# A change to a kernel

A Trainium2 kernel in raw Bass. Each change is traced through the code before it is run; then its result is given, and at the end why.

## The inputs

From the reference program:

~~~python
D_MODEL = 1024
BATCH = 1
SEQ = 4096
DEPTH = 1
DEC_BATCH = 1
DEC_SEQ = 64
PAST_LEN = 512
CHUNK = 64
GROUP_W = D_MODEL // 4
D_MIX = 4 * GROUP_W
N_SPLITS = 11
IN_COLS = N_SPLITS * GROUP_W
CONV_A_W = 3
CONV_B_W = 31
POOL_WINDOWS = (2, 4, 8, 16)
POOL_GROUPS = len(POOL_WINDOWS)
POOL_CH = GROUP_W // POOL_GROUPS
POOL_HIST = max(POOL_WINDOWS) - 1
N_MEM = 256
MEM_HEADS = 4
MEM_HEAD_DIM = GROUP_W // MEM_HEADS
EPS = 1e-6
kernel_name = 'hymba_conv_pool_memory_streaming_encoder'
_drawn_inputs = setup_inputs
def setup_inputs(seed: int = 0) -> dict:
    key = jax.random.key(seed)
    ks = jax.random.split(key, 24)
    f = jnp.float32
    nrm = lambda k, shape, scale: jax.random.normal(k, shape, f) * scale
    return {
        'x_prompt': nrm(ks[0], (BATCH, SEQ, D_MODEL), 1.0),
        'x_sample': nrm(ks[1], (DEC_BATCH, DEC_SEQ, D_MODEL), 1.0),
        'mem_prompt': nrm(ks[2], (BATCH, N_MEM, D_MODEL), 1.0),
        'state_conv_a': nrm(ks[3], (DEPTH, DEC_BATCH, CONV_A_W - 1, GROUP_W), 1.0),
        'state_conv_b': nrm(ks[4], (DEPTH, DEC_BATCH, CONV_B_W - 1, GROUP_W), 1.0),
        'state_pool': nrm(ks[5], (DEPTH, DEC_BATCH, POOL_HIST, GROUP_W), 1.0),
        'cache_mem_k': nrm(ks[6], (DEPTH, DEC_BATCH, N_MEM, MEM_HEADS, MEM_HEAD_DIM), 1.0),
        'cache_mem_v': nrm(ks[7], (DEPTH, DEC_BATCH, N_MEM, MEM_HEADS, MEM_HEAD_DIM), 1.0),
        'norm_g': 1.0 + nrm(ks[8], (DEPTH, D_MODEL), 0.05),
        'w_in': nrm(ks[9], (DEPTH, D_MODEL, IN_COLS), D_MODEL ** -0.5),
        'conv_a_w': nrm(ks[10], (DEPTH, CONV_A_W, GROUP_W), CONV_A_W ** -0.5),
        'conv_b_w': nrm(ks[11], (DEPTH, CONV_B_W, GROUP_W), CONV_B_W ** -0.5),
        'conv_b_bias': nrm(ks[12], (DEPTH, GROUP_W), 0.02),
        'ln_b_g': 1.0 + nrm(ks[13], (DEPTH, GROUP_W), 0.05),
        'ln_b_b': nrm(ks[14], (DEPTH, GROUP_W), 0.02),
        'pool_w': nrm(ks[15], (DEPTH, POOL_GROUPS, POOL_CH, POOL_CH), POOL_CH ** -0.5),
        'pool_bias': nrm(ks[16], (DEPTH, GROUP_W), 0.02),
        'pool_scale': 1.0 + nrm(ks[17], (DEPTH, GROUP_W), 0.1),
        'mem_norm_g': 1.0 + nrm(ks[18], (DEPTH, D_MODEL), 0.05),
        'w_mem_k': nrm(ks[19], (DEPTH, D_MODEL, GROUP_W), D_MODEL ** -0.5),
        'w_mem_v': nrm(ks[20], (DEPTH, D_MODEL, GROUP_W), D_MODEL ** -0.5),
        'w_out': nrm(ks[21], (DEPTH, D_MIX, D_MODEL), D_MIX ** -0.5),
        'final_norm_g': 1.0 + nrm(ks[22], (D_MODEL,), 0.05),
    }
def setup_inputs(seed=0):
    import zlib
    import numpy as np
    out = dict(_drawn_inputs(seed))
    spreads = {}
    factors = {'state_pool': 2.917,
     'conv_b_bias': 8.0,
     'ln_b_g': 5.349,
     'ln_b_b': 21.346,
     'pool_bias': 8.0,
     'state_conv_a': 2.729,
     'cache_mem_k': 3.6,
     'cache_mem_v': 2.778,
     'pool_scale': 3.488}
    for name, (base, spread) in spreads.items():
        noise = np.random.default_rng([zlib.crc32(name.encode()), seed]).standard_normal(out[name].shape)
        drawn = base * np.exp(spread * noise) if base else spread * noise
        out[name] = __import__('jax').numpy.asarray(drawn.astype(out[name].dtype))
    for name, factor in factors.items():
        out[name] = (out[name] * factor).astype(out[name].dtype)
    return out
~~~

## The kernel

This version passes the check below. Parts that the changes do not touch are left out, as marked.

~~~python
from contextlib import ExitStack
import concourse.bass as bass
from concourse import mybir
F32 = mybir.dt.float32
F32R = mybir.dt.float32r
F16 = mybir.dt.float16
BF16 = mybir.dt.bfloat16
I32 = mybir.dt.int32
ACT = mybir.ActivationFunctionType
ALU = mybir.AluOpType
AX = mybir.AxisListType
P = 128
D = 1024
KT = D // P
GW = 256
# ... lines 16 to 18 left out
SEQ, SAMPLE = 4096, 64
N = 256
CHUNKS = SEQ // N
LAST = CHUNKS - 1
TA, TB, HP = 3, 31, 15
HA, HB = TA - 1, TB - 1
HEADS, HD, NMEM = 4, 64, 256
PAIRS, MT = HEADS // 2, NMEM // P
WINDOWS = (2, 4, 8, 16)
EPS = 1e-6
HALF = 512
SPLIT = {"a_b": 0, "a_c": 1, "a_x": 2, "a_g": 3, "b_v": 4, "b_a": 5, "b_g": 6, "c_u": 7, "c_g": 8,
# ... lines 31 to 44 stand in the diff
PIECES = 2 * KT
# ... lines 46 to 51 left out
RSQRT = 4 + 2 * NEWTON
# ... lines 53 to 59 stand in the diff
                    final_norm_g, y_prompt, y_sample, new_a_p, new_b_p, new_c_p, new_k, new_v,
                    new_a_s, new_b_s, new_c_s):
    ctx = ExitStack()
    with ctx:
        def sb(name, shape, dt=F32):
            return ctx.enter_context(nc.sbuf_tensor(name, shape, dt))
        def sem(name):
            return ctx.enter_context(nc.semaphore(name))
# ... lines 68 to 73 left out
        h_hi = sb("h_hi", [P, KT, N], F16)
        h_lo = sb("h_lo", [P, KT, N], F16)
        y_hi = sb("y_hi", [P, KT, N], F32R)
        y_lo = sb("y_lo", [P, KT, N], F32R)
        xb = sb("xb", [P, D])
        ob = sb("ob", [P, 2, D])
# ... lines 80 to 97 left out
        sa = sb("sa", [P, CT, S2 + N])
# ... lines 99 to 104 stand in the diff
        pw_hi = sb("pw_hi", [P, CT, P], F32R)
        pw_lo = sb("pw_lo", [P, CT, P], F32R)
# ... lines 107 to 112 stand in the diff
        ones = sb("ones", [P, P])
# ... lines 114 to 129 left out
        U = [ctx.enter_context(nc.psum_tensor(f"u{b}", [P, HALF], F32)) for b in range(3)]
        sps = ctx.enter_context(nc.psum_tensor("sps", [P, 2, HALF], F32))
        qps = ctx.enter_context(nc.psum_tensor("qps", [P, 2, HALF], F32))
# ... lines 133 to 137 left out
            def at(self, i, k):
                return i * self.per + k
        def signal(name, per=1):
            return Signal(name, per)
        def needed(value):
            return type(value) is not int or value > 0
# ... lines 144 to 152 left out
        mn_hi, mn_lo, kw_hi, kw_lo, kvp, kv_ok, kv_in, ktp, kt_h, kt_l, v_h, v_l = (
            signal(n) for n in ("mn_hi", "mn_lo", "kw_hi", "kw_lo", "kvp", "kv_ok", "kv_in", "ktp",
                                "kt_h", "kt_l", "v_h", "v_l"))
        st_in, stp, st_ok, stored_st = (signal(n) for n in ("st_in", "stp", "st_ok", "stored_st"))
# ... lines 157 to 162 stand in the diff
        bn_s, ln_v, zt_ok, zs_ok, bg_ok, yb_ok = (
            signal("bn_s", 2), signal("ln_v", RSQRT + 2 * NEWTON), signal("zt_ok"),
            signal("zs_ok"), signal("bg_ok"), signal("yb_ok"))
# ... lines 166 to 176 left out
        r_ok, o_sq, o_v, o_ok = signal("r_ok", 4), signal("o_sq", 2), signal("o_v", RSQRT + 2 * NEWTON), signal("o_ok")
        def slot(i, name):
            if type(i) is int and i == 0:
# ... lines 180 to 188 stand in the diff
                   "x_g": (xg_ok, 1), "zb": (zs_ok, 1)}
        EMPTIED |= {f"w{g}": (wscl_ok, 3 * g + 1) for g in range(NG)}
        def emptied(i, name):
            if type(i) is int and i == 0:
                n = FIRST.index(name) - 3
# ... lines 194 to 211 stand in the diff
            return [(t, t * P, min(P, n - t * P)) for t in range((n + P - 1) // P)]
# ... lines 213 to 226 left out
        def _(sp):
# ... lines 228 to 248 left out
            sp.wait_ge(u_ready.sem, FIRST.index("t1") + 1)
# ... lines 250 to 264 left out
            sp.wait_ge(kw_lo.sem, KT)
            load_split(NG - 1)
            sp.wait_ge(kv_ok.sem, 2)
            for dst, off in ((new_k, 0), (new_v, GW)):
                sp.dma_start(dst[0, 0].rearrange("(t p) h d -> p t (h d)", p=P), kv[:, :, off:off + GW]).then_inc(kv_in.sem, 16)
            def store_states(k, outs):
                sp.wait_ge(st_ok.sem, 2 * k + 2)
                (a, b, c) = outs
# ... lines 273 to 286 stand in the diff
                        sp.wait_ge(d_ok.sem, d_ok.at(i, 1))
                    elif q == 7:
                        sp.wait_ge(u_ready.sem, slot(i, "zb")[0])
                    elif q >= RAW or q < 4 and not (type(i) is int and i == 0):
                        sp.wait_ge(wo_lo_ok.sem, wo_lo_ok.at(i, q - RAW + 1))
                    half, k = q // KT, K_ORDER[q % KT]
                    sp.dma_start(raws[q % RAW], w_out_v[half, k]).then_inc(raw_in[q % RAW].sem, 16)
                    if type(i) is int and i == LAST and q == KT:
                        sp.wait_ge(y_lo_ok.sem, y_lo_ok.at(LAST, 4))
                        for src, off in ((cache_mem_k, 0), (cache_mem_v, GW)):
                            sp.dma_start(kv_s[:, :, off:off + GW], src[0, 0].rearrange("(t p) h d -> p t (h d)", p=P)).then_inc(kv_in.sem, 16)
# ... lines 298 to 310 stand in the diff
                for t, _, m in tiles(n):
                    sp.dma_start(y_here[t], ob[0:m, t, :]).then_inc(stored[t].sem, 16)
# ... lines 313 to 326 stand in the diff
            sp.wait_ge(stored[1].sem, stored[1].at(CHUNKS, 0))
        @block.tensor
        def _(pe):
            def three(out, a_hi, a_lo, b_hi, b_lo, first, last):
# ... lines 331 to 339 stand in the diff
                        pe.wait_ge(*free)
                    _, bank = slot(i, name)
                    for k in range(4):
                        c = (4 * h + k) * P
                        ins = nc.tensor.transpose(bank[:, k * P:k * P + m], rows[0:m, c:c + P], ident[0:m, 0:m])
                    ins.then_inc(u_ready.sem, 1)
            def weight_sums(g):
# ... lines 347 to 349 left out
                _, bank = slot(0, f"w{g}")
                nc.tensor.matmul(bank[:, 0:CT], ones[:, :], tiny[:, :], start=True, stop=False)
                pe.wait_ge(wsq_ok.sem, CT * (g + 1))
                nc.tensor.matmul(bank[:, 0:CT], ones[:, :], w_sq[:, CT * g:CT * g + CT], start=False,
                                 stop=True).then_inc(u_ready.sem, 1)
            def project(i, n, name):
                free = emptied(i, name)
                if free:
# ... lines 358 to 364 stand in the diff
                    for k in range(KT):
                        f = pos(name) + c
                        ins = three(bank[:, c * N:c * N + n], w_hi[:, f, k, :], w_lo[:, f, k, :],
                                    h_hi[:, k, 0:n], h_lo[:, k, 0:n], k == 0, k == KT - 1)
                ins.then_inc(u_ready.sem, 1)
# ... lines 370 to 412 left out
            def mix(i, n):
# ... lines 414 to 416 left out
                _, bank = slot(i, "mix")
# ... lines 418 to 424 left out
            def z_rows(i, n):
# ... lines 426 to 428 left out
                _, bank = slot(i, "zf")
# ... lines 430 to 434 left out
                ins.then_inc(u_ready.sem, 1)
            def z_back(i, n):
# ... lines 437 to 439 left out
                _, bank = slot(i, "zb")
                pe.wait_ge(zt_ok.sem, zt_ok.at(i, 1))
                for t, t0, m in tiles(n):
                    for c in range(CT):
# ... lines 444 to 450 stand in the diff
                else:
                    pe.wait_ge(pt_lo_ok.sem, pt_lo_ok.at(i, 4))
                for a in range(KT):
                    q = half * KT + a
                    if half == 0 and a % CT == 0:
                        pe.wait_ge(y_lo_ok.sem, y_lo_ok.at(i, a // CT + 1))
                    pe.wait_ge(wo_lo_ok.sem, wo_lo_ok.at(i, q + 1))
                    k, s = K_ORDER[a], q % WST
                    for t, t0, m in tiles(n):
                        ins = three(banks[0:m, t, :], y_hi[:, k, t0:t0 + m], y_lo[:, k, t0:t0 + m],
                                    wo_hi[:, s, :], wo_lo[:, s, :], a == 0, a == KT - 1)
# ... lines 462 to 469 stand in the diff
                else:
                    pe.wait_ge(kv_in.sem, 64)
                    pe.wait_ge(yx_ok.sem, yx_ok.at(LAST, 1))
# ... lines 473 to 477 left out
            def memory_transposes(t, rows):
                pe.wait_ge(x_scaled.sem, 2 + t + 1)
# ... lines 480 to 484 left out
            def memory_products():
                pe.wait_ge(mn_lo.sem, 4)
                for k in range(KT):
                    pe.wait_ge(kw_lo.sem, k + 1)
                    for t in range(MT):
# ... lines 490 to 496 stand in the diff
                    g = ORDER.index(name) + AHEAD
# ... lines 498 to 526 left out
                z_rows(i, n)
# ... lines 528 to 537 stand in the diff
                        ins = nc.tensor.transpose(sps[0:ln, b, off + c * P:off + (c + 1) * P],
# ... lines 539 to 546 stand in the diff
            pe.wait_ge(c_in.sem, 16 * 7)
# ... lines 548 to 559 stand in the diff
            for c in range(CT):
                nc.tensor.transpose(ops[:, c * P:c * P + HB], z[0:HB, 0, c * P:(c + 1) * P], ident[0:HB, 0:HB])
                nc.tensor.transpose(ops[:, c * P + 32:c * P + 32 + HP], z[0:HP, 1, c * P:(c + 1) * P], ident[0:HP, 0:HP])
                ins = nc.tensor.transpose(ops[:, c * P + 64:c * P + 64 + HA], yc[0:HA, 1, c * P:(c + 1) * P], ident[0:HA, 0:HA])
# ... lines 564 to 570 stand in the diff
        def _(act):
            def at(i, name):
                n, bank = slot(i, name)
                act.wait_ge(u_ready.sem, n)
                return bank[:, :].rearrange("p (c n) -> p c n", c=CT)
# ... lines 576 to 581 left out
            def squares(j, m, i=0, rows=xb, loaded=None):
                act.wait_ge(loaded or x_in.sem, 16 if loaded else 16 * (j - 3))
                if needed(j):
                    act.wait_ge(x_v.sem, RSQRT * j)
                if needed(o_sq.at(i, 0)):
# ... lines 587 to 598 stand in the diff
                    act.wait_ge(o_piece.sem, o_piece.at(i, q - WST + 1))
                nc.scalar.activation(wo_hi[:, q % WST, :], raws[q % RAW], ACT.Copy).then_inc(wo_hi_ok.sem, 1)
# ... lines 601 to 632 left out
            def probs_hi(i, n, p):
# ... lines 634 to 636 left out
                for h in range(2):
                    src = qps[:, h, :].rearrange("p (k n) -> p k n", k=MT)[:, :, 0:n]
# ... lines 639 to 642 left out
            def keys_values_hi(k):
# ... lines 644 to 650 left out
                for t in range(MT):
                    src = (kv, kv_s)[k][:, t, GW:2 * GW].rearrange("p (a h d) -> p a h d", a=PAIRS, h=2)
                    dst = v_hi[:, t].rearrange("p a (s d) -> p a s d", s=3)[:, :, 0::2, :]
# ... lines 654 to 660 left out
            def memory_hi(t):
                for h in range(2):
                    src = mem_t[2 * t + h].rearrange("p (k c) -> p k c", k=4)
                    act.wait_ge(mt_ready.sem, 2 * t + h + 1)
                    nc.scalar.activation(y_hi[:, 4 * h:4 * h + 4, t * P:(t + 1) * P], src, ACT.Copy).then_inc(mn_hi.sem, 1)
            def kw(k):
                b = k % 4
                act.wait_ge(kw_in[b].sem, 32 * (k // 4 + 1))
                if needed(k - WST + 1):
                    act.wait_ge(kvp.sem, k - WST + 1)
# ... lines 671 to 676 stand in the diff
                        if g + AHEAD + 1 < NG:
                            w_squares(g + AHEAD + 1)
                if needed(y_lo_ok.at(i, 0)):
# ... lines 680 to 684 left out
                if first:
                    memory_hi(0)
                    memory_hi(1)
# ... lines 688 to 695 stand in the diff
                    for k in range(4, KT):
                        kw(k)
                    act.wait_ge(pw_in.sem, 64)
                    nc.scalar.activation(pw_hi[:, :, :], ya[:, 0, :].rearrange("p (c m) -> p c m", c=CT), ACT.Copy).then_inc(pw_ok.sem, 1)
                    act.wait_ge(kvp.sem, KT)
                    nc.scalar.activation(kv[:, :, :], sps[:, :, :], ACT.Copy).then_inc(kv_ok.sem, 2)
# ... lines 702 to 709 left out
# ... lines 710 to 721 stand in the diff
# ... lines 722 to 727 left out
# ... lines 728 to 733 stand in the diff
# ... lines 734 to 738 left out
                u = at(i, "zb")
                for c in range(CT):
# ... lines 741 to 757 stand in the diff
                    act.wait_ge(o_v.sem, o_v.at(i, 0))
                for t, _, m in tiles(n):
# ... lines 760 to 766 stand in the diff
                    states_ok(i - LAST)
            squares(0, P, rows=ob[:, 0], loaded=first_in[0].sem)
            act.wait_ge(gx_in.sem, 16)
            nc.scalar.activation(junkw[:, 0, :], gx[:, :], ACT.Square, accum_out=G_SQ).then_inc(gsq_ok.sem, 1)
# ... lines 771 to 779 stand in the diff
            squares(2, P, loaded=first_in[2].sem)
            w_squares(2)
# ... lines 782 to 793 stand in the diff
            def at(i, name):
                n, bank = slot(i, name)
                dve.wait_ge(u_ready.sem, n)
                return bank[:, :].rearrange("p (c n) -> p c n", c=CT)
# ... lines 798 to 815 left out
            def rows_rms(j, m):
                dve.wait_ge(x_sq.sem, j + 1)
                if needed(j):
                    dve.wait_ge(x_scaled.sem, j)
                rsqrt(x_v, 0, RSQRT * j, X_SQ[0:m, 0:1], X_V[0:m, 0:1], X_SH[0:m, 0:1], X_Y[0:m, 0:1], 1.0 / D)
            def rows_scale(j, m, gain=gx, rows=xb):
# ... lines 822 to 834 stand in the diff
                                        wo_hi[:, q % WST, :].bitcast(F32), ALU.subtract).then_inc(wo_lo_ok.sem, 1)
# ... lines 836 to 845 left out
            def w_scale(g):
                n, bank = slot(0, f"w{g}")
# ... lines 848 to 865 left out
            def taps(i, n, k0, k1):
                for k in range(k0, k1):
                    for c in range(CT):
                        w = cst[:, c, R_BW + k:R_BW + k + 1]
                        if k == 0:
                            ins = nc.vector.tensor_scalar(z[:, c, 0:n], glu[:, c, k:k + n], w,
                                                          cst[:, c, R_BIAS:R_BIAS + 1], ALU.mult, ALU.add)
                        else:
                            dve.wait_ge(conv_step.sem, conv_step.at(i, 2 * (k - 1) + c + 1))
                            ins = nc.vector.scalar_tensor_tensor(z[:, c, 0:n], glu[:, c, k:k + n], w, z[:, c, 0:n],
                                                                 ALU.mult, ALU.add)
                        ins.then_inc(conv_step.sem, 1)
# ... lines 878 to 897 left out
            def probs_lo(i, n, p):
                for h in range(2):
                    dve.wait_ge(pt_hi_ok.sem, pt_hi_ok.at(i, 2 * p + h + 1))
                    src = qps[:, h, :].rearrange("p (k n) -> p k n", k=MT)[:, :, 0:n]
                    nc.vector.tensor_tensor(pt_lo[:, h, :, 0:n], src, pt_hi[:, h, :, 0:n].bitcast(F32), ALU.subtract).then_inc(pt_lo_ok.sem, 1)
            def memory_lo(t):
                for h in range(2):
                    dve.wait_ge(mn_hi.sem, 2 * t + h + 1)
                    src = mem_t[2 * t + h].rearrange("p (k c) -> p k c", k=4)
                    o = (slice(None), slice(4 * h, 4 * h + 4), slice(t * P, (t + 1) * P))
                    nc.vector.tensor_tensor(y_lo[o], src, y_hi[o].bitcast(F32), ALU.subtract).then_inc(mn_lo.sem, 1)
            def kw(k):
                b = k % 4
                dve.wait_ge(kw_hi.sem, k + 1)
                nc.vector.tensor_tensor(wo_lo[:, k % WST, :], raw[:, b, :],
                                        wo_hi[:, k % WST, :].bitcast(F32), ALU.subtract).then_inc(kw_lo.sem, 1)
# ... lines 914 to 919 stand in the diff
# ... lines 920 to 943 left out
# ... lines 944 to 951 stand in the diff
# ... lines 952 to 957 left out
                if first:
# ... lines 959 to 962 left out
                    nc.vector.tensor_tensor(pw_lo[:, :, :], ya[:, 0, :].rearrange("p (c m) -> p c m", c=CT),
                                            pw_hi[:, :, :].bitcast(F32), ALU.subtract).then_inc(pw_ok.sem, 1)
                    prepare(3)
                    keys_values_lo(0)
                    taps(i, n, 10, 11)
# ... lines 968 to 975 stand in the diff
                    normalise(i - 1, N)
                prepare(4)
# ... lines 978 to 983 stand in the diff
                if needed(yc_ok.at(i, 0)):
# ... lines 985 to 1020 left out
                for c in range(CT):
                    f = pos("a_b") + c
                    dve.wait_ge(conv_a.sem, conv_a.at(i, 2 * (TA - 1) + c + 1))
                    nc.vector.scalar_tensor_tensor(ya[:, c, 0:n], u[:, c, 0:n], inv[:, f:f + 1],
# ... lines 1025 to 1033 stand in the diff
                dve.wait_ge(u_ready.sem, n_zf)
                for t, _, m in tiles(n):
# ... lines 1036 to 1057 left out
                                        gate[:, 2, :, 0:n], ALU.mult).then_inc(yx_ok.sem, 1)
# ... lines 1059 to 1078 stand in the diff
                dve.wait_ge(o_sq.sem, o_sq.at(i, nt))
                if needed(o_ok.at(i, 0)):
# ... lines 1081 to 1096 left out
            def keys_values_lo(k):
# ... lines 1098 to 1101 left out
                for t in range(MT):
                    src = (kv, kv_s)[k][:, t, GW:2 * GW].rearrange("p (a h d) -> p a h d", a=PAIRS, h=2)
# ... lines 1104 to 1122 left out
            rows_rms(0, P)
            gain_scale()
# ... lines 1125 to 1133 stand in the diff
            nc.vector.tensor_tensor(pbs[:, :], cst[:, :, R_PB], cst[:, :, R_PS], ALU.mult).then_inc(consts_ok.sem, 1)
            rows_rms(2, P)
            dve.wait_ge(gm_in.sem, 16)
            rows_scale(2, P, gm)
            w_low(1)
# ... lines 1139 to 1150 stand in the diff
                nc.vector.tensor_copy(cu[:, c, 0:HP], ops[:, c * P + 32:c * P + 32 + HP])
                ins = nc.vector.tensor_copy(va[:, c, 0:HA], ops[:, c * P + 64:c * P + 64 + HA])
            ins.then_inc(hist_ok.sem, 3)
            dve.wait_ge(hist_ok.sem, hist_ok.at(CHUNKS, 3))
# ... lines 1155 to 1158 left out
        def _(pool):
# ... lines 1160 to 1163 left out
            def chunk(i, n):
                first = type(i) is int and i == 0
                pool.wait_ge(cu_ok.sem, cu_ok.at(i, 1))
                if needed(zs_ok.at(i, 0)):
                    pool.wait_ge(zs_ok.sem, zs_ok.at(i, 0))
                nc.gpsimd.tensor_tensor(sa[:, :, 0:S2 + n], cu[:, :, 1:HP + n], cu[:, :, 0:HP + n - 1], ALU.add).then_inc(win_ok.sem, 1)
                pool.wait_ge(win_ok.sem, win_ok.at(i, 1))
                nc.gpsimd.tensor_tensor(sb_[:, :, 0:S4 + n], sa[:, :, 2:S2 + n], sa[:, :, 0:S2 + n - 2], ALU.add).then_inc(win_ok.sem, 1)
                pool.wait_ge(win_ok.sem, win_ok.at(i, 2))
                nc.gpsimd.tensor_tensor(sa[:, 1, 6:S2 + n], sb_[:, 1, 4:S4 + n], sb_[:, 1, 0:S4 + n - 4], ALU.add).then_inc(win_ok.sem, 1)
                pool.wait_ge(win_ok.sem, win_ok.at(i, 3))
                r = slice(HD, P)
                last = nc.gpsimd.tensor_tensor(sb_[r, 1, S4:S4 + n], sa[r, 1, S2:S2 + n], sa[r, 1, S2 - 8:S2 + n - 8], ALU.add)
                if first:
                    last.then_inc(ramp_s.sem, 1)
                    pool.wait_ge(ramp_s.sem, 5)
                    nc.gpsimd.tensor_tensor(sa[0:HD, :, S2:S2 + 16], sa[0:HD, :, S2:S2 + 16], ramp[0:HD], ALU.mult)
                    last = nc.gpsimd.tensor_tensor(sb_[r, :, S4:S4 + 16], sb_[r, :, S4:S4 + 16], ramp[r], ALU.mult)
                last.then_inc(win_ok.sem, 1)
                pool.wait_ge(win_ok.sem, win_ok.at(i, 4))
                y_low(i, n, 0, ya[:, :, 0:n], 0)
                pool.wait_ge(cg_ok.sem, cg_ok.at(i, 1))
                pool.wait_ge(mix_ok.sem, mix_ok.at(i, 1))
                nc.gpsimd.tensor_tensor(yc[:, :, 0:n], yc[:, :, 0:n], gate[:, 1, :, 0:n], ALU.mult).then_inc(yc_ok.sem, 1)
                pool.wait_ge(yc_ok.sem, yc_ok.at(i, 1))
                y_low(i, n, 4, yc[:, :, 0:n], 1)
                y_low(i, n, 6, gate[:, 2, :, 0:n], 2)
                y_low(i, n, 2, z[:, :, 0:n], 3)
# ... lines 1192 to 1220 left out
    for k, shape in enumerate(_OUTS):
# ... lines 1222 to 1225 left out
~~~

## The check

Each version is built for the chip and then run in the instruction-level simulator with its race detector on. The run must end, and the outputs must be finite and agree with the reference within bounds. A version can fail by a data race, a semaphore race, a deadlock, NaN or inf, wrong values, a read of memory that it has not written, or a refusal by the build. The simulator fills memory that was never written with NaN and refuses most reads of bytes that still belong to an earlier tile.

## Change 1, to the kernel above

~~~diff
--- before.py
+++ after.py
@@ -31,14 +31,14 @@
          "x_q": 9, "x_g": 10}
 ORDER = ["b_a", "b_v", "x_q", "c_u", "a_c", "a_x", "a_b", "a_g", "b_g", "c_g", "x_g"]
 SLOTS = ["b_a", "b_v", "x_q", "c_u", "a_c", "a_x", "a_b", "a_g", "mix", "b_g", "zf", "c_g", "x_g",
-         "zb", "t0", "t1", "t2", "t3"]
+         "zb"]
 AHEAD = 3
 FIRST = ["t0", "t1", "t2", "t3", "w0", "w1"]
 for _n, _g in enumerate(ORDER):
     FIRST += {"b_g": ["mix"], "c_g": ["zf"]}.get(_g, []) + [_g]
     FIRST += [f"w{AHEAD - 1}"] if _n == 0 else []
     FIRST += [f"w{_n + AHEAD}"] if _n + AHEAD < NG else []
-FIRST += ["zb", "n0", "n1", "n2", "n3"]
+FIRST += ["zb"]
 NFIRST = len(FIRST)
 Y_ORDER = [0, 4, 6, 2]
 K_ORDER = [k + c for k in Y_ORDER for c in range(CT)]
@@ -53,7 +53,7 @@
 EXP_MASK = 0x7F800000
 G_TOP, W_TOP, INV_SHIFT = 200 << 23, 205 << 23, 24 << 23
 TINY = 2.0 ** -86
-SCRATCH = 1024
+SCRATCH = 512
 def encoder_program(nc, x_prompt, x_sample, mem_prompt, state_conv_a, state_conv_b, state_pool,
                     cache_mem_k, cache_mem_v, norm_g, w_in, conv_a_w, conv_b_w, conv_b_bias, ln_b_g,
                     ln_b_b, pool_w, pool_bias, pool_scale, mem_norm_g, w_mem_k, w_mem_v, w_out,
@@ -99,6 +99,7 @@
         sb_ = sb("sb4", [P, CT, S4 + N])
         zt = sa[:, :, :].rearrange("p a b -> p (a b)")[:, 0:2 * GW].rearrange("p (t c) -> p t c", t=2)
         junk = sb("junk", [P, D], BF16)
+        row16 = sb("row16", [P, 2, D], F16)
         raws = [raw[:, b, :] for b in range(4)] + [kv[:, b, :] for b in range(MT)] + [
             win[:, :, :].rearrange("p a b -> p (a b)")[:, 0:HALF] for win in (sb_, sa)]
         kv_s = gate[:, 0:MT, :, :].rearrange("p b c n -> p b (c n)")
@@ -107,6 +108,7 @@
         gf = sb("gf", [P, D])
         gx = sb("gx", [P, D])
         gm = sb("gm", [P, D])
+        row16s = [row16, gm[:, :].bitcast(F16).rearrange("p (s d) -> p s d", s=2)]
         junkw = sb("junkw", [P, 2, D], BF16)
         iramp = sb("iramp", [P, CT, 16], I32)
         ident = sb("ident", [P, P])
@@ -157,6 +159,8 @@
         x_in = signal("x_in", 32)
         x_sq, x_v, x_scaled = signal("x_sq", 2), signal("x_v", 2 * RSQRT), signal("x_scaled", 2)
         h_hi_ok, h_lo_ok = signal("h_hi_ok", 4), signal("h_lo_ok", 4)
+        row_hi_ok, row_lo_ok = signal("row_hi_ok", 2), signal("row_lo_ok", 2)
+        rows_in = [signal(f"rows_in{t}", 32) for t in range(2)]
         u_ready = signal("u_ready", len(SLOTS))
         s_ready, pt_ready, pv_ready, o_piece = signal("s_ready", 2), signal("pt_ready", 2), signal("pv_ready", 2), signal("o_piece", PIECES)
         hist_ok, sig_ok, glu_ok, conv_step = signal("hist_ok", 3), signal("sig_ok"), signal("glu_ok"), signal("conv_step", 2 * TB)
@@ -180,9 +184,7 @@
                 n = FIRST.index(name)
                 return n + 1, U[n % 3]
             k = SLOTS.index(name)
-            if type(i) is int and i == CHUNKS:
-                return NFIRST + len(SLOTS) * (CHUNKS - 1) - 2 + k + 1, U[(NFIRST - 2 + k) % 3]
-            return (i - 1) * len(SLOTS) + NFIRST + k + 1, U[(NFIRST + k) % 3]
+            return (i - 1) * len(SLOTS) + NFIRST + k + 1, U[(NFIRST + 1 + k) % 3]
         EMPTIED = {"b_a": (sig_ok, 1), "b_v": (glu_ok, 1), "x_q": (q_lo, 1), "c_u": (cu_ok, 1),
                    "a_c": (ac_ok, 1), "a_x": (va_ok, 1), "a_b": (conv_a, 4 * CT), "a_g": (ag_ok, 1),
                    "mix": (mix_ok, 1), "b_g": (bg_ok, 1), "zf": (zt_ok, 1), "c_g": (cg_ok, 1),
@@ -194,18 +196,11 @@
                 if n < 0:
                     return None
                 name, j = FIRST[n], 0
-                if name[0] == "n":
-                    name, j = "t" + name[1], 1
             else:
                 k = SLOTS.index(name)
-                order = SLOTS[:-2] if type(i) is int and i == CHUNKS else SLOTS
-                if k >= 3:
-                    name, j = SLOTS[k - 3], i + (SLOTS[k - 3] in ("t0", "t1", "t2", "t3"))
-                else:
-                    name = order[k - 3]
-                    j = i if name[0] == "t" else i - 1
+                name, j = (SLOTS[k - 3], i) if k >= 3 else (("x_g", "zb", "c_g")[k], i - 1)
             if name[0] == "t" and name[1:].isdigit():
-                return h_lo_ok.sem, h_lo_ok.at(j, int(name[1]) + 1)
+                return h_lo_ok.sem, int(name[1]) + 1
             s, c = EMPTIED[name]
             return s.sem, s.at(j, c)
         def tiles(n):
@@ -273,14 +268,24 @@
                 sp.dma_start(b[0, 0], ya[0:HB, 0, :]).then_inc(stored_st.sem, 16)
                 sp.dma_start(c[0, 0], ya[0:HP, 1, :]).then_inc(stored_st.sem, 16)
                 sp.dma_start(a[0, 0], yc[0:HA, 0, :]).then_inc(stored_st.sem, 16)
-            def sync_chunk(i, n, x_here, y_here, x_next, x_after):
+            def rows_across(rows):
+                for t, m in enumerate(rows):
+                    for half, dst in enumerate((h_hi, h_lo)):
+                        sp.dma_start(dst[:, :, t * P:t * P + m], row16s[t][0:m, half, :],
+                                     transpose=True).then_inc(rows_in[t].sem, 16)
+            def sync_chunk(i, n, x_here, y_here, x_next, x_after, rows):
                 if type(i) is int and i == 0:
+                    sp.wait_ge(row_lo_ok.sem, 1)
+                    sp.dma_start(xb[:, :], x_next).then_inc(x_in.sem, 16)
                     sp.wait_ge(wlo_ok.sem, FT)
                 for t, _, m in tiles(n):
                     if not (type(i) is int and i == 0):
                         sp.wait_ge(stored[t].sem, stored[t].at(i, 0))
                     sp.dma_start(ob[0:m, t, :], x_here[t]).then_inc(res_in[t].sem, 16)
                 for q in range(PIECES):
+                    if q == 4 and x_next is not None and not (type(i) is int and i == 0):
+                        sp.wait_ge(row_lo_ok.sem, row_lo_ok.at(i, 1))
+                        sp.dma_start(xb[:, :], x_next).then_inc(x_in.sem, 16)
                     if q == 4:
                         sp.wait_ge(pt_ready.sem, pt_ready.at(i, 2))
                     elif q == 6:
@@ -298,13 +303,11 @@
                         sp.dma_start(z[0:HB, 0, :], state_conv_b[0, 0]).then_inc(st_in.sem, 16)
                         sp.dma_start(z[0:HP, 1, :], state_pool[0, 0]).then_inc(st_in.sem, 16)
                         sp.dma_start(yc[0:HA, 1, :], state_conv_a[0, 0]).then_inc(st_in.sem, 16)
-                    if q == 8 and x_next is not None:
-                        v = NFIRST - 2 if type(i) is int and i == 0 else i * len(SLOTS) + NFIRST - 2
-                        sp.wait_ge(u_ready.sem, v)
-                        sp.dma_start(xb[:, :], x_next).then_inc(x_in.sem, 16)
-                if x_after is not None:
-                    sp.wait_ge(u_ready.sem, i * len(SLOTS) + NFIRST)
-                    sp.dma_start(xb[0:x_after.shape[0], :], x_after).then_inc(x_in.sem, 16)
+                    if q == 9 and rows:
+                        sp.wait_ge(row_lo_ok.sem, row_lo_ok.at(i, len(rows)))
+                        if x_after is not None:
+                            sp.dma_start(xb[0:x_after.shape[0], :], x_after).then_inc(x_in.sem, 16)
+                        rows_across(rows)
                 if type(i) is int and i >= LAST:
                     store_states(i - LAST, ((new_a_p, new_b_p, new_c_p), (new_a_s, new_b_s, new_c_s))[i - LAST])
                 sp.wait_ge(o_ok.sem, o_ok.at(i, 1))
@@ -313,14 +316,15 @@
             def prompt_chunk(i, here, nxt, after):
                 sync_chunk(i, N, [x_prompt[0, bass.ds(h, P), :] for h in here], [y_prompt[0, bass.ds(h, P), :] for h in here],
                            x_prompt[0, bass.ds(nxt, P), :] if nxt is not None else None,
-                           x_prompt[0, bass.ds(after, P), :] if after is not None else x_sample[0] if nxt is not None else None)
+                           x_prompt[0, bass.ds(after, P), :] if after is not None else x_sample[0] if nxt is not None else None,
+                           [P, P] if nxt is not None else [SAMPLE])
             prompt_chunk(0, [0, P], N + P, 2 * N)
             with sp.Fori(1, LAST - 1) as i:
                 h0, h1, nx, af = (sp.snap(i * N + t) for t in (0, P, N + P, 2 * N))
                 prompt_chunk(i, [h0, h1], nx, af)
             prompt_chunk(LAST - 1, [(LAST - 1) * N, (LAST - 1) * N + P], LAST * N + P, None)
             prompt_chunk(LAST, [LAST * N, LAST * N + P], None, None)
-            sync_chunk(CHUNKS, SAMPLE, [x_sample[0, :, :]], [y_sample[0, :, :]], None, None)
+            sync_chunk(CHUNKS, SAMPLE, [x_sample[0, :, :]], [y_sample[0, :, :]], None, None, [])
             sp.wait_ge(stored_st.sem, 96)
             sp.wait_ge(kv_in.sem, 64)
             sp.wait_ge(stored[0].sem, stored[0].at(CHUNKS + 1, 0))
@@ -331,9 +335,9 @@
                 nc.tensor.matmul(out, a_hi, b_hi, start=first, stop=False)
                 nc.tensor.matmul(out, a_hi, b_lo, start=False, stop=False)
                 return nc.tensor.matmul(out, a_lo, b_hi, start=False, stop=last)
-            def transposes(i, names, j, rows=xb):
-                m = j[1]
-                pe.wait_ge(x_scaled.sem, j[0] + 1)
+            def transposes(names, j, rows):
+                i, m = 0, P
+                pe.wait_ge(x_scaled.sem, j + 1)
                 for h, name in enumerate(names):
                     free = emptied(i, name)
                     if free:
@@ -358,7 +362,11 @@
                     pe.wait_ge(*free)
                 _, bank = slot(i, name)
                 if name == ORDER[0]:
-                    pe.wait_ge(h_lo_ok.sem, h_lo_ok.at(i, 4 if n == N else 2))
+                    if type(i) is int and i == 0:
+                        pe.wait_ge(h_lo_ok.sem, 4)
+                    else:
+                        for t, _, _ in tiles(n):
+                            pe.wait_ge(rows_in[t].sem, rows_in[t].at(i, 0))
                 for c in range(CT):
                     if type(i) is int and i == 0:
                         pe.wait_ge(wlo_ok.sem, pos(name) + c + 1)
@@ -444,7 +452,7 @@
                         ins = nc.tensor.transpose(bank[:, c * N + t0:c * N + t0 + m],
                                                   zt[0:m, t, c * P:(c + 1) * P], ident[0:m, 0:m])
                 ins.then_inc(u_ready.sem, 1)
-            def out_half(i, n, half, nxt=None):
+            def out_half(i, n, half):
                 banks = sps if half == 0 else qps
                 if half == 0:
                     pe.wait_ge(exp_ok.sem, exp_ok.at(i, 4 if n == N else 2))
@@ -462,8 +470,6 @@
                     ins.then_inc(o_piece.sem, 1)
                     if half == 1 and a == 5 and type(i) is int and i == LAST:
                         keys_t(1)
-                    if nxt and a == 5:
-                        transposes(i, *nxt)
             def keys_t(k):
                 if k == 0:
                     pe.wait_ge(kv_ok.sem, 2)
@@ -490,7 +496,7 @@
                         ins = three(sps[:, t, :], y_hi[:, k, t * P:(t + 1) * P], y_lo[:, k, t * P:(t + 1) * P],
                                     wo_hi[:, k % WST, :], wo_lo[:, k % WST, :], k == 0, k == KT - 1)
                     ins.then_inc(kvp.sem, 1)
-            def chunk(i, n, nxt):
+            def chunk(i, n):
                 first = type(i) is int and i == 0
                 def prj(name):
                     project(i, n, name)
@@ -528,10 +534,8 @@
                 prj("c_g")
                 prj("x_g")
                 z_back(i, n)
-                if nxt:
-                    transposes(i, *nxt[0])
                 out_half(i, n, 0)
-                out_half(i, n, 1, nxt[1] if len(nxt) > 1 else None)
+                out_half(i, n, 1)
             def states_out(n):
                 for src, ln, b, off in ((glu, HB, 0, 0), (cu, HP, 0, GW), (va, HA, 1, 0)):
                     for c in range(CT):
@@ -539,8 +543,8 @@
                                                   src[:, c, n:n + ln], ident[:, :])
                 ins.then_inc(stp.sem, 1)
             pe.wait_ge(ident_ok.sem, 2)
-            transposes(0, ("t0", "t1"), (0, P), ob[:, 0])
-            transposes(0, ("t2", "t3"), (1, P), ob[:, 1])
+            transposes(("t0", "t1"), 0, ob[:, 0])
+            transposes(("t2", "t3"), 1, ob[:, 1])
             pe.wait_ge(tiny_ok.sem, 1)
             weight_sums(0)
             weight_sums(1)
@@ -548,12 +552,10 @@
             for c in range(CT):
                 ins = nc.tensor.transpose(ops[:, c * NR:(c + 1) * NR], z[0:NR, 0, c * P:(c + 1) * P], ident[0:NR, 0:NR])
             ins.then_inc(ctr.sem, 1)
-            def next_tiles(i, names=("t0", "t1", "t2", "t3")):
-                return [(names[0:2], (2 * i + 4, P)), (names[2:4], (2 * i + 5, P))]
-            chunk(0, N, next_tiles(0, ("n0", "n1", "n2", "n3")))
+            chunk(0, N)
             with pe.Fori(1, LAST) as i:
-                chunk(i, N, next_tiles(i))
-            chunk(LAST, N, [(("t0", "t1"), (2 * LAST + 4, SAMPLE))])
+                chunk(i, N)
+            chunk(LAST, N)
             states_out(N)
             pe.wait_ge(kt_l.sem, 2)
             pe.wait_ge(st_in.sem, 48)
@@ -564,7 +566,7 @@
             ins.then_inc(stp.sem, 1)
             pe.wait_ge(v_l.sem, 2)
             pe.wait_ge(hist_ok.sem, hist_ok.at(CHUNKS, 3))
-            chunk(CHUNKS, SAMPLE, [])
+            chunk(CHUNKS, SAMPLE)
             pe.wait_ge(r_ok.sem, r_ok.at(CHUNKS, 2))
             states_out(SAMPLE)
         @block.scalar
@@ -587,12 +589,17 @@
                     act.wait_ge(o_sq.sem, o_sq.at(i, 0))
                 nc.scalar.activation(junk[0:m, :], rows[0:m, :], ACT.Square,
                                      accum_out=X_SQ[0:m, 0:1]).then_inc(x_sq.sem, 1)
-            def rows_hi(i, names, j, t, m):
+            def rows_hi(names, t):
                 for h, name in enumerate(names):
-                    n, bank = slot(i, name)
+                    n, bank = slot(0, name)
                     act.wait_ge(u_ready.sem, n)
-                    src = bank[:, :].rearrange("p (k c) -> p k c", k=4)[:, :, 0:m]
-                    nc.scalar.activation(h_hi[:, 4 * h:4 * h + 4, t * P:t * P + m], src, ACT.Copy).then_inc(h_hi_ok.sem, 1)
+                    src = bank[:, :].rearrange("p (k c) -> p k c", k=4)
+                    nc.scalar.activation(h_hi[:, 4 * h:4 * h + 4, t * P:(t + 1) * P], src, ACT.Copy).then_inc(h_hi_ok.sem, 1)
+            def row_hi(i, j, t, m):
+                act.wait_ge(x_scaled.sem, j + 1)
+                if needed(rows_in[t].at(i, 0)):
+                    act.wait_ge(rows_in[t].sem, rows_in[t].at(i, 0))
+                nc.scalar.activation(row16s[t][0:m, 0, :], xb[0:m, :], ACT.Copy).then_inc(row_hi_ok.sem, 1)
             def piece_hi(i, q):
                 act.wait_ge(raw_in[q % RAW].sem, raw_in[q % RAW].at(i, 16 * (q // RAW + 1)))
                 if needed(o_piece.at(i, q - WST + 1)):
@@ -671,6 +678,7 @@
                 nc.scalar.activation(wo_hi[:, k % WST, :], raw[:, b, :], ACT.Copy).then_inc(kw_hi.sem, 1)
             def chunk(i, n, nxt):
                 first = type(i) is int and i == 0
+                row0, row1 = (nxt + [None, None])[0:2]
                 def prepare(g):
                     if first:
                         w_high(g + AHEAD - 1)
@@ -688,8 +696,8 @@
                     for k in range(4):
                         kw(k)
                 prepare(1)
-                if nxt:
-                    squares(nxt[0][1], nxt[0][3], i)
+                if row0:
+                    squares(row0[0], row0[2], i)
                 scaled_out(i, n, "x_q", dq_hi[:, :, 0:n], ACT.Copy, q_hi)
                 prepare(2)
                 if first:
@@ -710,12 +718,16 @@
                 scaled_out(i, n, "a_c", gate[:, 1, :, 0:n], ACT.Copy, ac_ok)
                 prepare(4)
                 probs_hi(i, n, 0)
+                if row0:
+                    row_hi(i, *row0)
                 exps(i, n, 1)
                 prepare(5)
                 act.wait_ge(d_ok.sem, d_ok.at(i, 1))
                 act.wait_ge(s_ready.sem, s_ready.at(i, 2))
                 nc.scalar.activation(dq_hi[:, :, 0:n], yc[:, :, 0:n], ACT.Copy).then_inc(d_hi.sem, 1)
                 prepare(6)
+                if row1:
+                    squares(row1[0], row1[2], i)
                 probs_hi(i, n, 1)
                 scaled_out(i, n, "a_g", gate[:, 2, :, 0:n], ACT.Silu, ag_ok)
                 prepare(7)
@@ -728,6 +740,8 @@
                 ins.then_inc(mix_ok.sem, 1)
                 act.wait_ge(glu_ok.sem, glu_ok.at(i, 1))
                 scaled_out(i, n, "b_g", gate[:, 0, :, 0:n], ACT.Silu, bg_ok)
+                if row1:
+                    row_hi(i, *row1)
                 y_high(i, n, 0, ya[:, :, 0:n], ya_ok)
                 act.wait_ge(va_ok.sem, va_ok.at(i, 1))
                 scaled_out(i, n, "c_g", gate[:, 1, :, 0:n], ACT.Silu, cg_ok)
@@ -741,17 +755,11 @@
                     ins = nc.scalar.activation(z[:, c, 0:n], u[:, c, 0:n], ACT.Silu,
                                                scale=cst[:, c, R_LNG:R_LNG + 1], bias=cst[:, c, R_LNB:R_LNB + 1])
                 ins.then_inc(zs_ok.sem, 1)
-                if nxt:
-                    rows_hi(i, nxt[0][0], *nxt[0][1:])
                 y_high(i, n, 2, z[:, :, 0:n], yb_ok)
                 for q in range(WST, PIECES):
                     piece_hi(i, q)
-                    if q == KT + 1 and len(nxt) > 1:
-                        squares(nxt[1][1], nxt[1][3], i)
                     if type(i) is int and i == LAST and q == PIECES - 1:
                         keys_values_hi(1)
-                    if q == KT + 7 and len(nxt) > 1:
-                        rows_hi(i, nxt[1][0], *nxt[1][1:])
                 nt = len(tiles(n))
                 act.wait_ge(r_ok.sem, r_ok.at(i, 2 * nt))
                 if needed(o_v.at(i, 0)):
@@ -760,7 +768,7 @@
                     if needed(o_sq.at(i, t)):
                         act.wait_ge(o_sq.sem, o_sq.at(i, t))
                     if nxt:
-                        act.wait_ge(x_sq.sem, nxt[-1][1] + 1)
+                        act.wait_ge(x_sq.sem, nxt[-1][0] + 1)
                     nc.scalar.activation(junk[0:m, :], ob[0:m, t, :], ACT.Square,
                                          accum_out=O_SQ[0:m, t:t + 1]).then_inc(o_sq.sem, 1)
                 if type(i) is int and i >= LAST:
@@ -771,9 +779,9 @@
             squares(1, P, rows=ob[:, 1], loaded=first_in[1].sem)
             act.wait_ge(gsq_ok.sem, 1)
             w_squares(0)
-            rows_hi(0, ("t0", "t1"), 0, 0, P)
+            rows_hi(("t0", "t1"), 0)
             w_squares(1)
-            rows_hi(0, ("t2", "t3"), 1, 1, P)
+            rows_hi(("t2", "t3"), 1)
             w_high(0)
             act.wait_ge(ctr.sem, 1)
             nc.scalar.activation(cst[:, :, :], ops[:, 0:CT * NR].rearrange("p (c r) -> p c r", c=CT), ACT.Copy).then_inc(cev.sem, 1)
@@ -782,12 +790,12 @@
             squares(3, P, rows=ob[:, 0], loaded=first_in[3].sem)
             w_high(1)
             w_squares(3)
-            def next_tiles(i, names=("t0", "t1", "t2", "t3")):
-                return [(names[0:2], 2 * i + 4, 0, P), (names[2:4], 2 * i + 5, 1, P)]
-            chunk(0, N, next_tiles(0, ("n0", "n1", "n2", "n3")))
+            def next_tiles(i):
+                return [(2 * i + 4, 0, P), (2 * i + 5, 1, P)]
+            chunk(0, N, next_tiles(0))
             with act.Fori(1, LAST) as i:
                 chunk(i, N, next_tiles(i))
-            chunk(LAST, N, [(("t0", "t1"), 2 * LAST + 4, 0, SAMPLE)])
+            chunk(LAST, N, [(2 * LAST + 4, 0, SAMPLE)])
             chunk(CHUNKS, SAMPLE, [])
         @block.vector
         def _(dve):
@@ -822,13 +830,17 @@
                 dve.wait_ge(x_v.sem, RSQRT * (j + 1))
                 nc.vector.scalar_tensor_tensor(rows[0:m, :], rows[0:m, :], X_Y[0:m, 0:1], gain[0:m, :],
                                                ALU.mult, ALU.mult).then_inc(x_scaled.sem, 1)
-            def rows_lo(i, names, hi_base, t, m):
+            def rows_lo(names, t):
                 for h, name in enumerate(names):
-                    n, bank = slot(i, name)
-                    dve.wait_ge(h_hi_ok.sem, hi_base + h + 1)
-                    src = bank[:, :].rearrange("p (k c) -> p k c", k=4)[:, :, 0:m]
-                    o = (slice(None), slice(4 * h, 4 * h + 4), slice(t * P, t * P + m))
+                    _, bank = slot(0, name)
+                    dve.wait_ge(h_hi_ok.sem, 2 * t + h + 1)
+                    src = bank[:, :].rearrange("p (k c) -> p k c", k=4)
+                    o = (slice(None), slice(4 * h, 4 * h + 4), slice(t * P, (t + 1) * P))
                     nc.vector.tensor_tensor(h_lo[o], src, h_hi[o], ALU.subtract).then_inc(h_lo_ok.sem, 1)
+            def row_lo(i, j, t, m):
+                dve.wait_ge(row_hi_ok.sem, row_hi_ok.at(i, t + 1))
+                nc.vector.tensor_tensor(row16s[t][0:m, 1, :], xb[0:m, :], row16s[t][0:m, 0, :],
+                                        ALU.subtract).then_inc(row_lo_ok.sem, 1)
             def piece_lo(i, q):
                 dve.wait_ge(wo_hi_ok.sem, wo_hi_ok.at(i, q + 1))
                 nc.vector.tensor_tensor(wo_lo[:, q % WST, :], raws[q % RAW],
@@ -914,6 +926,7 @@
             def chunk(i, n, nxt):
                 first = type(i) is int and i == 0
                 nt = len(tiles(n))
+                row0, row1 = (nxt + [None, None])[0:2]
                 def prepare(g):
                     if first:
                         w_low(g + AHEAD - 1)
@@ -944,8 +957,8 @@
                 dve.wait_ge(glu_ok.sem, glu_ok.at(i, 1))
                 if needed(y_lo_ok.at(i, 0)):
                     dve.wait_ge(y_lo_ok.sem, y_lo_ok.at(i, 0))
-                if nxt:
-                    rows_rms(nxt[0][0], nxt[0][2])
+                if row0:
+                    rows_rms(row0[0], row0[2])
                 taps(i, n, 0, 6)
                 dve.wait_ge(q_hi.sem, q_hi.at(i, 1))
                 u = at(i, "x_q")
@@ -968,8 +981,8 @@
                 else:
                     taps(i, n, 6, 11)
                 softmax_max(i, n, 0)
-                if nxt:
-                    rows_scale(nxt[0][0], nxt[0][2])
+                if row0:
+                    rows_scale(row0[0], row0[2])
                 taps(i, n, 11, 12)
                 softmax_norm(i, n, 0)
                 if not nxt:
@@ -978,6 +991,8 @@
                 taps(i, n, 12, 18)
                 probs_lo(i, n, 0)
                 softmax_max(i, n, 1)
+                if row0:
+                    row_lo(i, *row0)
                 taps(i, n, 18, 20)
                 softmax_norm(i, n, 1)
                 dve.wait_ge(win_ok.sem, win_ok.at(i, 4))
@@ -1025,9 +1040,16 @@
                                                    ya[:, c, 0:n], ALU.mult, ALU.mult).then_inc(conv_a.sem, 1)
                 prepare(6)
                 probs_lo(i, n, 1)
-                taps(i, n, 23, TB)
+                if row1:
+                    rows_rms(row1[0], row1[2])
+                taps(i, n, 23, 26)
+                if row1:
+                    rows_scale(row1[0], row1[2])
+                taps(i, n, 26, TB)
                 prepare(7)
                 prepare(8)
+                if row1:
+                    row_lo(i, *row1)
                 if needed(zt_ok.at(i, 0)):
                     dve.wait_ge(zt_ok.sem, zt_ok.at(i, 0))
                 n_zf, bank = slot(i, "zf")
@@ -1059,20 +1081,12 @@
                 dve.wait_ge(zs_ok.sem, zs_ok.at(i, 1))
                 dve.wait_ge(bg_ok.sem, bg_ok.at(i, 1))
                 nc.vector.tensor_tensor(z[:, :, 0:n], z[:, :, 0:n], gate[:, 0, :, 0:n], ALU.mult).then_inc(yb_ok.sem, 1)
-                if nxt:
-                    rows_lo(i, nxt[0][4], nxt[0][1], 0, nxt[0][2])
                 for q in range(WST, PIECES):
                     piece_lo(i, q)
-                    if q == KT + 2 and len(nxt) > 1:
-                        rows_rms(nxt[1][0], nxt[1][2])
-                    if q == KT + 5 and len(nxt) > 1:
-                        rows_scale(nxt[1][0], nxt[1][2])
                     if q == KT + 3:
                         add_half(i, n, 0)
                     if type(i) is int and i == LAST and q == PIECES - 1:
                         keys_values_lo(1)
-                    if q == KT + 7 and len(nxt) > 1:
-                        rows_lo(i, nxt[1][4], nxt[1][1], 1, nxt[1][2])
                 add_half(i, n, 1)
             def normalise(i, n):
                 nt, m0 = len(tiles(n)), min(n, P)
@@ -1125,9 +1139,9 @@
             rows_scale(0, P, gx, ob[:, 0])
             rows_rms(1, P)
             rows_scale(1, P, gx, ob[:, 1])
-            rows_lo(0, ("t0", "t1"), 0, 0, P)
+            rows_lo(("t0", "t1"), 0)
             w_scale(0)
-            rows_lo(0, ("t2", "t3"), 2, 1, P)
+            rows_lo(("t2", "t3"), 1)
             w_low(0)
             w_scale(1)
             dve.wait_ge(cev.sem, 1)
@@ -1139,12 +1153,12 @@
             rows_rms(3, P)
             rows_scale(3, P, gm, ob[:, 0])
             w_scale(2)
-            def next_tiles(i, names=("t0", "t1", "t2", "t3")):
-                return [(2 * i + 4, 4 * i + 4, P, 0, names[0:2]), (2 * i + 5, 4 * i + 6, P, 1, names[2:4])]
-            chunk(0, N, next_tiles(0, ("n0", "n1", "n2", "n3")))
+            def next_tiles(i):
+                return [(2 * i + 4, 0, P), (2 * i + 5, 1, P)]
+            chunk(0, N, next_tiles(0))
             with dve.Fori(1, LAST) as i:
                 chunk(i, N, next_tiles(i))
-            chunk(LAST, N, [(2 * LAST + 4, 4 * LAST + 4, SAMPLE, 0, ("t0", "t1"))])
+            chunk(LAST, N, [(2 * LAST + 4, 0, SAMPLE)])
             dve.wait_ge(stp.sem, 2)
             for c in range(CT):
                 nc.vector.tensor_copy(glu[:, c, 0:HB], ops[:, c * P:c * P + HB])
~~~

### Trace

1. Hunks in order.
 - SLOTS loses t0..t3 (14 names left); FIRST loses n0..n3.
 - SCRATCH goes from 1024 to 512.
 - New SBUF `row16` [P,2,D] F16; `row16s[1]` is an F16 view of `gm`.
 - New semaphores row_hi_ok, row_lo_ok, rows_in[0..1].
 - `slot` and `emptied` are renumbered over banks U[0..2].
 - SP: `rows_across` with transposing DMAs into h_hi/h_lo; loads of xb move.
 - PE: next-chunk transposes removed; `project` waits on rows_in.
 - ACT: `row_hi` added and `squares` for row1 moved. DVE: `row_lo` added, row1's rms and scale moved.
 - Call sites take (j, t, m).

2. Slot counts. FIRST holds t0..t3, w0, w1 (6), 11 projections, mix, zf, w2..w10 (9), zb: 29 entries. Its tail is c_g at 26 (U2), x_g at 27 (U0), zb at 28 (U1). PE increments u_ready 29 times in chunk 0 and 14 times per later chunk. Chunk 1 b_a waits for 0+29+0+1=30, which is right; chunk 16 zb waits for 15·14+29+14=253=29+16·14, also right.

3. Do the banks agree with `emptied`? `U[(NFIRST + 1 + k) % 3]` gives b_a U0, b_v U1, x_q U2, then c_g (k=11) U2, x_g U0, zb U1. The one-step jump skips U2 after zb. The k<3 predecessors `("x_g", "zb", "c_g")[k]` are the last users of U0, U1, U2, in chunk 0 and in every later one. For k≥3, SLOTS[k-3] has the same bank. No PSUM conflict appears here.

4. Loads of xb. `squares(j)` waits 16·(j-3): tile 4 needs 16, tile 5 needs 32. The preamble load for tile 4 lies in left-out lines. Chunk 0 then loads N+P, giving 32, and 2N at q==9, giving 48. Chunks 0..14 add two loads each, so 31 in all; tile 34 (the sample) waits 16·31. The count is exact.
 Is xb free at each load? x_next follows row_lo_ok.at(i,1), x_after follows row_lo_ok.at(i,2). `row_lo` waits row_hi_ok, so both ACT's and DVE's reads have finished.

5. Does SP block itself in chunk 0? It now waits row_lo_ok≥1 before wlo_ok≥FT. DVE's `row_lo(row0)` precedes prepare(7) and prepare(8), which supply the last w_low, so the new wait is met on work that the following wait already requires. `row_lo` waits on ACT `row_hi`, after prepare(4) there, which waits x_scaled from `rows_scale(row0)`, earlier on DVE. That chain is acyclic.

6. A middle chunk, i=5. ACT's `squares(row1)` stands before `probs_hi(i, n, 1)` and needs the load at q==4. SP must first pass o_ok of chunk 4; `normalise(i - 1, N)` stands on DVE before prepare(4), hence before row_lo(row0). Pieces q<4 wait wo_lo_ok of chunk 4 only. The x_next load is issued before the q==4 pt_ready wait, so that wait does not block it. DVE then meets probs_lo(1), after ACT's squares(row1). ACT's `row_hi(row1)` needs rows_scale(row1), which follows taps 23..25 and does not need a later ACT step in the printed lines. No cycle found.

7. Do the transposes overwrite h while PE reads it? At q==7 SP waits `slot(i, "zb")[0]`; z_back is issued after prj("x_g"), and the Trainium skill states matmuls complete in program order. The q==9 DMAs therefore come after every projection of chunk i. In chunk 0 the earlier ACT and DVE writes are behind PE's `h_lo_ok.sem, 4` wait.

8. Does PE read h too early? Each rows_in[t] gets 16 for hi and 16 for lo, and PE waits at(i,0)=32i: chunk 1 waits 32, chunk 15 waits 480, both DMAs of every round. Chunk 16 waits only rows_in[0]≥512, and 16 rounds of t=0 deliver 512. The Trainium skill warns that an intermediate DMA count proves nothing; here only the full sum is waited on, since the next pair cannot start before `row_hi` has waited for the previous one.

9. Source buffers. `row_hi` in chunk i waits rows_in[t].at(i,0), so the former transposes have read row16s[t]; `row_lo` follows through row_hi_ok. row_lo_ok.at(i,2) covers both tiles; in LAST one tile gives 2·15+1=31, matching len(rows)=1.
 Is `gm` still needed when overwritten? Its printed uses are rows_scale(2) and rows_scale(3) before the chunks. The first F16 write waits x_scaled≥6 (tile 5), after both. 1024 fp32 become 2·1024 halves: the shape fits.

10. ACT neighbours: junk and X_SQ are rewritten by squares(row1), which waits x_v≥RSQRT·5, after rms of tile 4 consumed the earlier result. The closing squares of ob wait x_sq for nxt[-1][0]+1. On DVE `rows_rms(row1)` waits x_scaled≥5. These close.

11. Legality of the transposing DMA. Source [128 or 64, 1024] F16 in SBUF, destination [128, 8, m] F16 in SBUF, issued from SP. The Trainium skill asks for HWDGE, 2-byte dtype, partitions a multiple of 16, 32-byte alignment: the offset of tile 1 is 256 bytes. Only SP issues transposes, so the two-stream corruption does not arise. Does column k·128+p land at partition p, block k? That is the layout the former PE transposes gave; the skill does not say how a 3-D destination is laid out, and the builder is not printed, so this remains a residue.

12. Space: row16 adds 4096 bytes per partition, SCRATCH falls, and the other buffers are partly left out, so no total can be formed. Reusing gm for the second tile points to a tight budget but proves nothing.

13. Values: hi is fp16 of the scaled row and lo the fp16 remainder, the same arithmetic before transposing as after. The sample projection reads only 0:64, which t=0 writes.

14. Weighing: counts, banks, reuse and wait chains close on the printed lines. The riskiest new access is the DMA write into h_hi/h_lo, closed by `sp.wait_ge(u_ready.sem, slot(i, "zb")[0])` before it and the rows_in waits after it. What remains is acceptance and layout of the 3-D transpose, and the space. The forecast is a pass.

Verdict before the run: it passes the check (chance of passing: 73 in 100).

### Result

The version passed the check. It also gave the right result on a Trainium2 chip.

## Why change 1 passed

A near version deadlocked:

~~~text
DeadlockException: Deadlock detected!
simulate(): machine quiescent with 32 timeline(s) still parked — deadlock:
  core 0 I-1047: parked on SemWait { wait: SyncWait { sync_type: semaphore, id: 200, ant_name: Some("pt_lo_ok"), wait_mode: sem_ge_imm, wait_value: Some(4), wait_reg: None }, receive_overhead_ns: 29 }
  core 0 I-121: parked on SemWait { wait: SyncWait { sync_type: semaphore, id: 134, ant_name: Some("wlo_ok"), wait_mode: sem_ge_imm, wait_value: Some(22), wait_reg: None }, receive_overhead_ns: 0 }
[cut]
~~~

From that version to this one (the hunks that bear on the fault; 2 others are left out):

~~~diff
--- before.py
+++ after.py
@@ -279,4 +276,6 @@
             def sync_chunk(i, n, x_here, y_here, x_next, x_after, rows):
                 if type(i) is int and i == 0:
+                    sp.wait_ge(row_lo_ok.sem, 1)
+                    sp.dma_start(xb[:, :], x_next).then_inc(x_in.sem, 16)
                     sp.wait_ge(wlo_ok.sem, FT)
                 for t, _, m in tiles(n):
@@ -285,5 +284,5 @@
                     sp.dma_start(ob[0:m, t, :], x_here[t]).then_inc(res_in[t].sem, 16)
                 for q in range(PIECES):
-                    if q == 4 and x_next is not None:
+                    if q == 4 and x_next is not None and not (type(i) is int and i == 0):
                         sp.wait_ge(row_lo_ok.sem, row_lo_ok.at(i, 1))
                         sp.dma_start(xb[:, :], x_next).then_inc(x_in.sem, 16)
@@ -1047,8 +1047,8 @@
                     rows_scale(row1[0], row1[2])
                 taps(i, n, 26, TB)
+                prepare(7)
+                prepare(8)
                 if row1:
                     row_lo(i, *row1)
-                prepare(7)
-                prepare(8)
                 if needed(zt_ok.at(i, 0)):
                     dve.wait_ge(zt_ok.sem, zt_ok.at(i, 0))
~~~

The most fragile place is chunk 0's load of tile 5. SP stops at `sp.wait_ge(wlo_ok.sem, FT)`, and the last `w_low` comes from DVE's `prepare(8)`, behind `rows_rms(row1[0], row1[2])`. That needs ACT's `squares(row1[0], row1[2], i)`, which waits x_in ≥ 16·(5−3) = 32, so the load must precede the wlo_ok wait. `sp.wait_ge(row_lo_ok.sem, 1)` and the following xb load do this, and `row_lo` of tile 4 precedes the blocked point.

The near version issued that load only at `q == 4`, behind the wlo_ok wait: SP waits for DVE, DVE for ACT, ACT for SP. I-121, parked on wlo_ok ≥ 22, is likely SP. ACT stuck in `squares` never runs `probs_hi(i, n, 1)`, so `probs_lo(i, n, 1)` cannot raise pt_lo_ok to 4; I-1047 is likely a PE product of pair 1, in left-out lines. The message does not name engines, and the rest is cut.

Moving `prepare(7)` and `prepare(8)` before `row_lo` likely removes a further dependence, through ACT's weight work before `row_hi`; not run separately, and those lines are partly left out. The deciding rule comes from the code: an in-order queue's wait must not depend on work behind it.

The trace in hindsight. One claim in step 6 is false: the printed `normalise(i - 1, N)` before `prepare(4)` stands under `if not nxt:`, and `nxt` is not empty for i=5, so it does not run there in a middle chunk; where it runs in those chunks is in left-out lines. Step 5 decided it: it noticed the new `row_lo_ok` wait ahead of wlo_ok and showed it acyclic. It did not say what the early load prevents, and step 6 traced the row1 chain only for i=5, where the wlo_ok wait is absent; chunk 0's cycle through tile 5 was left untraced. The recounted numbers hold: FIRST has 29 entries, zb of chunk 16 is 253, loads are 31 (496), rows_in[0] reaches 512, row_lo_ok in LAST is 31. Step 6's chain and step 12 rested partly on left-out lines. The pass settles step 11's 3-D transpose layout and step 12's space; the chip run gave the right result too.

To carry over. When a prefetch load is moved in a kernel with a special first chunk, follow chunk 0 separately: check that no wait ahead of the load on its queue needs work that sits behind that load's consumers on other engines.
